# A change to a kernel

A Trainium2 kernel in raw Bass for eight cores. Each change is traced through the code before it is run; then its result is given, and at the end why.

## The inputs

From the reference program:

~~~python
D_MODEL = 1024
BATCH = 8
SEQ = 2048
DEPTH = 4
DEC_BATCH = 128
DEC_SEQ = 4
PAST_LEN = 16384
PAGE_SIZE = 128
W_A = D_MODEL
N_BLK_A = 8
BLK_A = W_A // N_BLK_A
W_B = D_MODEL
CONV_A = 4
CONV_B = 3
LRU_C = 8.0
ALPHA = (2.0 * DEPTH) ** 0.25
BETA = (8.0 * DEPTH) ** -0.25
LN_EPS = 1e-6
N_IN = 2 * W_A + 4 * W_B + 2 * D_MODEL
SPLITS = (W_A, 2 * W_A, 2 * W_A + W_B, 2 * W_A + 2 * W_B, 2 * W_A + 3 * W_B,
          2 * W_A + 4 * W_B, 2 * W_A + 4 * W_B + D_MODEL)
kernel_name = "hybrid_rglru_shortconv_adaln_deepnorm_step"
def setup_inputs(seed: int = 0) -> dict:
    key = jax.random.key(seed)
    ks = jax.random.split(key, 24)
    nrm = jax.random.normal
    f32 = jnp.float32
    a0 = jax.random.uniform(ks[12], (DEPTH, W_A), f32, 0.9, 0.999)
    return {
        "x_prompt": nrm(ks[0], (BATCH, SEQ, D_MODEL), f32),
        "x_sample": nrm(ks[1], (DEC_BATCH, DEC_SEQ, D_MODEL), f32),
        "state_rglru_h": 0.5 * nrm(ks[2], (DEPTH, DEC_BATCH, W_A), f32),
        "state_rglru_conv": nrm(ks[3], (DEPTH, DEC_BATCH, CONV_A - 1, W_A), f32),
        "state_sconv": 0.5 * nrm(ks[4], (DEPTH, DEC_BATCH, CONV_B - 1, W_B), f32),
        "c_prompt": nrm(ks[5], (BATCH, D_MODEL), f32),
        "c_sample": nrm(ks[6], (DEC_BATCH, D_MODEL), f32),
        "w_c": 0.5 * D_MODEL ** -0.5 * nrm(ks[7], (DEPTH, D_MODEL, 3 * D_MODEL), f32),
        "b_c": 0.01 * nrm(ks[8], (DEPTH, 3 * D_MODEL), f32),
        "w_in": D_MODEL ** -0.5 * nrm(ks[9], (DEPTH, D_MODEL, N_IN), f32),
        "conv_a_w": CONV_A ** -0.5 * nrm(ks[10], (DEPTH, CONV_A, W_A), f32),
        "conv_a_b": 0.01 * nrm(ks[11], (DEPTH, W_A), f32),
        "w_r": BLK_A ** -0.5 * nrm(ks[13], (DEPTH, N_BLK_A, BLK_A, BLK_A), f32),
        "b_r": 0.01 * nrm(ks[14], (DEPTH, W_A), f32),
        "w_i": BLK_A ** -0.5 * nrm(ks[15], (DEPTH, N_BLK_A, BLK_A, BLK_A), f32),
        "b_i": 0.01 * nrm(ks[16], (DEPTH, W_A), f32),
        "lru_lambda": jnp.log(a0) - jnp.log1p(-a0),
        "conv_b_w": CONV_B ** -0.5 * nrm(ks[17], (DEPTH, CONV_B, W_B), f32),
        "w_a_out": BETA * W_A ** -0.5 * nrm(ks[18], (DEPTH, W_A, D_MODEL), f32),
        "w_b_out": BETA * W_B ** -0.5 * nrm(ks[19], (DEPTH, W_B, D_MODEL), f32),
        "w_o": BETA * D_MODEL ** -0.5 * nrm(ks[20], (DEPTH, D_MODEL, D_MODEL), f32),
        "ln_g": 1.0 + 0.05 * nrm(ks[21], (DEPTH, D_MODEL), f32),
        "ln_b": 0.01 * nrm(ks[22], (DEPTH, D_MODEL), f32),
    }
~~~

## The kernel

This version passes the check below. Parts that the changes do not touch are left out, as marked.

~~~python
import contextlib
import numpy as np
import concourse.bass as bass
import concourse.mybir as mybir
from concourse.bass_utils import run_bass_kernel_spmd
F32 = mybir.dt.float32
BF16 = mybir.dt.bfloat16
AF = mybir.ActivationFunctionType
ALU = mybir.AluOpType
D = 1024
NCH = 8
DEPTH = 4
NCORES = 8
SEQ = 2048
NSB = 16
ST = 4
ALPHA = (2.0 * DEPTH) ** 0.25
# ... lines 18 to 24 stand in the diff
    def __init__(self, name, solo=False):
        self.name = name
        self.solo = solo
        self.w = None
        self.rs = []
        self.const = False
class Op:
    __slots__ = ("eng", "fn", "deps", "sem", "val", "inc", "cost", "lat", "tbl", "idx", "start", "finish", "dma", "lock", "xfer")
ENGS = ("pe", "act", "dve", "pool", "sp")
SYNC_LAT = 0.08
TBL_SWITCH = 1.3
WINDOW = 100
PRIO_Q = 0.4
HOLD = 8
class Prog:
# ... lines 40 to 48 left out
    def add(self, eng, fn, reads=(), writes=(), dma=None, cost=0.3, lat=0.0, tbl=0, lock=False, xfer=0.0):
# ... lines 50 to 62 left out
        op.cost = cost
        op.lat = lat
# ... lines 65 to 67 left out
        op.dma = dma
        op.lock = lock
        op.xfer = xfer
# ... lines 71 to 76 left out
        else:
            if dma not in self.dsem:
                self.dsem[dma] = self.stack.enter_context(self.nc.semaphore("dsem_" + dma))
                self.dcnt[dma] = 0
            self.dcnt[dma] += 16
            op.sem = self.dsem[dma]
# ... lines 83 to 99 left out
    def schedule(self):
        pend = {e: list(self.q[e]) for e in ENGS}
# ... lines 102 to 180 left out
    def emit(self):
# ... lines 182 to 207 left out
        with nc.Block() as block:
            @block.tensor
            def _(e):
                run("pe", e)
            @block.scalar
            def _(e):
                run("act", e)
            @block.vector
            def _(e):
                run("dve", e)
            @block.gpsimd
            def _(e):
                run("pool", e)
            @block.sync
            def _(e):
# ... lines 223 to 230 left out
def _build(nc, stack):
    P = Prog(nc, stack)
    def dram(name, shape, kind):
        return nc.dram_tensor(name, shape, F32, kind=kind).ap()
# ... lines 235 to 237 left out
    cvec_d = dram("cvec", [17, D], "ExternalInput")
    prm_d = dram("prm", [64, D], "ExternalInput")
    wmain_d = dram("wmain", [DEPTH * UNITS_PER_LAYER, 128, 2048], "ExternalInput")
    wc_d = dram("wc", [DEPTH * 12, 128, 2048], "ExternalInput")
    ident_d = dram("ident", [128, 128], "ExternalInput")
# ... lines 243 to 246 left out
    def sb(name, shape, dt=F32):
        return stack.enter_context(nc.sbuf_tensor(name, shape, dt))
    def grid(name):
        return [[Buf(f"{name}{c}_{n}") for n in range(3)] for c in range(NCH)]
    X = sb("X", [128, NCH, TW])
    HN = sb("HN", [128, NCH, SEQ + 64], BF16)
    YA = sb("YA", [128, NCH, TW], BF16)
    YB = sb("YB", [128, NCH, TW], BF16)
    MG = sb("MG", [128, NCH, 576], BF16)
    XB, YAB, YBB, MGB = grid("X"), grid("YA"), grid("YB"), grid("MG")
    HNB = [[Buf(f"HN{c}_{n}") for n in range(5)] for c in range(NCH)]
    WB = [sb(f"WB{i}", [128, 2048], BF16) for i in range(NWB)]
    WBB = [Buf(f"WB{i}") for i in range(NWB)]
    WG = sb("WG", [128, 2048], BF16)
    WGB = Buf("WG")
    PRM = sb("PRM", [128, NCH, 64])
    PRMB = Buf("PRM")
    SST = sb("SST", [128, NCH, 96])
    SSTB = [Buf(f"SST{c}") for c in range(NCH)]
    PST = sb("PST", [128, DEPTH, NCH, 6])
    PSTB = [[Buf(f"PST{l}_{c}") for c in range(NCH)] for l in range(DEPTH)]
    MOD = sb("MOD", [128, 2, 24, 17])
# ... lines 269 to 271 left out
    SH = sb("SH", [128, DEPTH, NCH])
    S1 = sb("S1", [128, DEPTH, NCH])
    HBR = sb("HBR", [128, DEPTH, NCH])
    HBI = sb("HBI", [128, DEPTH, NCH])
    DERB = Buf("DER")
    IDN = sb("IDN", [128, 128])
    IDNB = Buf("IDN")
    ONES = sb("ONES", [128, 128])
    ONESB = Buf("ONES")
    class Ring:
        def __init__(self, name, n, w, dt=F32):
            t = sb(name, [128, n * w], dt)
            self.t = t
            self.ap = [t[:, i * w:(i + 1) * w] for i in range(n)]
            self.b = [Buf(f"{name}{i}") for i in range(n)]
            self.n = n
            self.k = 0
        def next(self):
            i = self.k
            self.k = (i + 1) % self.n
# ... lines 292 to 298 stand in the diff
        RP[nm, "s"] = Ring("S" + nm, 1 if nm == "TAB" else n, narrow)
    RP["XAb", "p"] = Ring("PXAb", 2, 512, BF16)
    RP["XAb", "s"] = Ring("SXAb", 2, 64, BF16)
    RP["R", "p"] = Ring("PR", 1, 512)
    RP["R", "s"] = Ring("SR", 1, 64)
    RP["G", "s"] = Ring("SG", 2, 64)
    LT = sb("LT", [128, 4 * 512])
    LTA = [LT[:, i * 512:(i + 1) * 512] for i in range(4)]
    LTB = [Buf(f"LT{i}") for i in range(4)]
    lt = {"k": 0, "io": 0}
    def next_lt():
        k = lt["k"]
        lt["k"] = (k + 1) % 4
        return LTA[k], LTB[k]
    def next_io():
        k = lt["io"]
        lt["io"] = 1 - k
        return k, LT[:, k * 1024:(k + 1) * 1024], LTB[2 * k:2 * k + 2]
    STA = sb("STA", [128, 4, 12])
# ... lines 318 to 325 stand in the diff
    AXX = mybir.AxisListType.X
    PS = [stack.enter_context(nc.psum_tensor(f"PS{i}", [128, 1024], F32)) for i in range(4)]
    BANKB = [Buf(f"BANK{i}", True) for i in range(8)]
    psn = {p.name for p in PS}
    def bank(i):
        return PS[i // 2][:, (i % 2) * 512:(i % 2) * 512 + 512]
    state = {"n": 0}
    used = [0, 1, 2, 3]
    held = [0, 0, 0, 0]
    def next_pair(hold=0):
        state["n"] += 1
        n = state["n"]
        k = min((i for i in range(4) if held[i] <= n), key=lambda i: used[i])
        used[k] = n + 4
        held[k] = n + hold
        return k
    def parts(t):
        r = [(t % 2, (t % 2) * 512, 512, "p")]
        if t == 1:
            r.append((2, 1024, 64, "s"))
        return r
    def home(t, kind):
        return (t, t * 512) if kind == "p" else (4, SEQ)
    def spread(base, extra):
        out = []
        for i, x in enumerate(base):
            out += x
            out += extra.get(i, [])
# ... lines 354 to 367 stand in the diff
    plan += [("M", 0, u) for u in (0, 4, 1, 5, 2, 6, 3, 7)]
    plan += [("HE", 0, 0), ("HE", 0, 1), ("RX",)]
    for s in range(NST + 1):
        a, la = s % 4, s // 4
# ... lines 372 to 384 stand in the diff
        l = la + 1
        if l < DEPTH:
            eight = [("M", l, u) for u in (0, 4, 1, 5, 2, 6, 3, 7)]
            if l == 1:
                per = {2: eight}
            else:
                per = {0: eight[:4], 1: eight[4:]}
            per.setdefault(2, []).extend([("M", l, 8), ("M", l, 9)] if l > 1 else [])
            per[3] = [("M", l, 10), ("M", l, 11)] if l > 1 else [("M", l, u) for u in (8, 9, 10, 11)]
            for i, m in enumerate(per.get(a, [])):
                step(ex, i * 5 // 8 if s == 2 else 2 * i + 1, m)
        if s >= 2:
            if ly < DEPTH - 1:
                step(ex, -1, ("LA", y, ly))
                step(ex, 5 if s == 2 else 3, ("LB", y, ly))
            elif y < 2:
                step(ex, -1, ("LN", y, ly))
                step(ex, 5, ("Y", y))
            elif s == NST:
                step(ex, 0, ("E", 2, 0))
                step(ex, 2, ("E", 2, 1))
# ... lines 406 to 432 stand in the diff
    SCRB = [Buf(f"SCR{i}") for i in range(DEPTH * UNITS_PER_LAYER)]
    def units_of(at):
# ... lines 435 to 444 stand in the diff
    def load_unit(dst, dstB, key, t, u, reads=()):
        plain = t is not None and (t > 0 or u >= UNITS_PER_LAYER) and u % UNITS_PER_LAYER > 0
# ... lines 447 to 453 stand in the diff
        else:
            P.add("sp", lambda e: e.dma_start(out=dst[:, :], in_=scr_d[u]), reads=[SCRB[u]], writes=[dstB],
                  dma=f"wh{key}", cost=0.4, lat=2.2, xfer=1.56)
    casts = []
    def cast_unit(u, after):
        k = len(casts)
        rd = [after] + ([SCRB[casts[k - 8]]] if k >= 8 else [])
        P.add("pool", lambda e: e.dma_start(out=scr_d[u], in_=wmain_d[u]), reads=rd, writes=[SCRB[u]],
              dma=f"pc{k % 8}", cost=0.6, lat=2.2, xfer=DMA_US)
        casts.append(u)
# ... lines 464 to 477 stand in the diff
        while ws["load"] < len(seq) and ws["load"] < ws["free"] + NWB:
            j = ws["load"]
            slot = j % NWB
            load_unit(WB[slot], WBB[slot], slot, *seq[j])
            ws["load"] += 1
    def ws_get():
        ws_pump()
        i = ws["get"]
        assert i < ws["load"]
        ws["get"] += 1
        return WB[i % NWB], WBB[i % NWB]
    def ws_release(n=1):
        ws["free"] += n
        ws_pump()
# ... lines 492 to 495 left out
    TBL = {AF.Tanh: 1, AF.Exp: 1, AF.Sqrt: 2, AF.Ln: 3}
    def act(out, in_, func, reads, writes, bias=None, scale=None):
        kw = {}
        nap = 0
        if bias is not None:
            kw["bias"] = bias
            nap += 0 if isinstance(bias, float) else 1
        if scale is not None:
            kw["scale"] = scale
            nap += 0 if isinstance(scale, float) else 1
        cost = (0.05 if in_ps(in_) else 0.093) + 0.093 * nap + fs(out) * 0.000833
        return P.add("act", lambda e: e.activation(out=out, in_=in_, func=func, **kw), reads, writes,
                     cost=cost, lat=0.17, tbl=TBL.get(func, 0))
    def ew(eng, fn, out, ins, reads, writes, ptr=False, rate=0.00104):
        n = fs(out)
        sbuf_ins = sum(1 for a in ins if not in_ps(a))
        if eng == "pool":
            cost, lock = 0.1 + n * (0.00217 if len(ins) > 1 else 0.0009), True
        else:
            fast = len(ins) == 1 and sbuf_ins == 1 and rate < 0.001
            cost = 0.068 + n * rate + (0.06 if ptr else 0.0)
            lock = (len(ins) > 1 and sbuf_ins > 1) or fast
        return P.add(eng, fn, reads, writes, cost=cost, lat=0.16, lock=lock)
    def tt(eng, out, in0, in1, op, reads, writes):
        return ew(eng, lambda e: e.tensor_tensor(out=out, in0=in0, in1=in1, op=op), out, [in0, in1], reads, writes)
    def ts(eng, out, in0, s1, op0, reads, writes):
        return ew(eng, lambda e: e.tensor_scalar(out=out, in0=in0, scalar1=s1, scalar2=None, op0=op0), out, [in0],
                  reads, writes, rate=0.00052)
    def stt(out, in0, scalar, in1, op0, op1, reads, writes):
        return ew("dve", lambda e: e.scalar_tensor_tensor(out=out, in0=in0, scalar=scalar, in1=in1, op0=op0, op1=op1),
                  out, [in0, in1], reads, writes, ptr=not isinstance(scalar, float))
    def cp(eng, out, in_, reads, writes):
        if eng == "act":
            return act(out, in_, AF.Copy, reads, writes)
        return ew(eng, lambda e: e.tensor_copy(out=out, in_=in_), out, [in_], reads, writes,
                  rate=0.00104 if in_ps(in_) else 0.00052)
    def mm_group(out, pairs, reads, writes, per=None):
        def fn(e):
            ins = None
            n = len(pairs)
            for i, (l_, r_) in enumerate(pairs):
                ins = e.matmul(out, l_, r_, start=(i == 0), stop=(i == n - 1))
            return ins
        if per is None:
            per = max(0.0285, 0.0025 + fs(out) / 2400.0)
        return P.add("pe", fn, reads, writes, cost=per * len(pairs), lat=0.25)
# ... lines 542 to 550 left out
    def rows_T(src_ap, nrows, eng="sp", lat=2.2):
        k, io, iob = next_io()
        P.add(eng, lambda e: e.dma_start(out=io[:nrows, :], in_=src_ap), writes=iob, dma=f"io{k}{eng}", cost=0.1, lat=lat,
              xfer=1.6)
        pr = next_pair()
        bb = [BANKB[2 * pr], BANKB[2 * pr + 1]]
        for c in range(NCH):
            transpose(PS[pr][:, c * 128:c * 128 + nrows], io[:nrows, c * 128:(c + 1) * 128], IDN[:nrows, :nrows],
                      reads=iob + [IDNB], writes=[bb[c // 4]])
        return PS[pr], bb
# ... lines 561 to 565 left out
        pst, bb = rows_T(src, r, lat=8.0)
# ... lines 567 to 581 left out
    def rstd(h, eps):
        k = 2 * h
        act(RS[:, k:k + 2, 0:1], MV[:, k:k + 2, 1:2], AF.Sqrt, [STB[h]], [STB[h]], bias=float(eps))
        P.add("dve", lambda e: e.reciprocal(out=RS[:, k:k + 2, 0:1], in_=RS[:, k:k + 2, 0:1]), [STB[h]], [STB[h]],
              cost=0.12, lat=0.16)
# ... lines 587 to 590 left out
    def raw_x(t, tb, sl, sB):
        pr = next_pair()
        bb = [BANKB[2 * pr], BANKB[2 * pr + 1]]
# ... lines 594 to 598 left out
    def entry(t, h):
        slots = []
        for tb in (2 * h, 2 * h + 1):
            if t == 0:
# ... lines 603 to 605 left out
                key = f"st{tb}"
            else:
                k, io, sB = next_io()
                sl = io.rearrange("p (a b) -> p a b", b=512)
                key = f"io{k}"
            src = xp_d[t * 512 + tb * 128:t * 512 + tb * 128 + 128, :].rearrange("r (a b) -> r a b", b=512)
            P.add("act" if t == 0 else "sp", lambda e, sl=sl, src=src: e.dma_start(out=sl, in_=src), reads=[IDNB] + LTB if t == 0 else [], writes=sB, dma=key,
                  cost=0.5, lat=2.2, xfer=1.6)
# ... lines 614 to 653 left out
    ex = {"k": 0}
    exslots = []
    def leave(t, h):
        n, c0 = t % 2, (t % 2) * 512
        l = DEPTH - 1
        if not exslots:
            gt, bt = RP["TZ", "p"], RP["BX", "p"]
            for k, (r, row) in enumerate(((gt, 11), (bt, 12))):
                rowap = prm_d[l * 16 + row:l * 16 + row + 1, :]
                src = bass.AP(rowap.tensor, rowap.offset, [[0, 128], [1, D]])
                P.add("sp", lambda e, r=r, src=src: e.dma_start(out=r.t[:, :], in_=src), writes=r.b, dma=f"gb{k}",
                      cost=0.5, lat=2.2, xfer=1.6)
            for nm in ("XA", "TR", "TI", "A"):
                exslots.append(RP[nm, "p"])
        gt, bt = RP["TZ", "p"], RP["BX", "p"]
        prs = []
        for i in range(2):
            tb = 2 * h + i
            pr = next_pair()
# ... lines 673 to 679 stand in the diff
            tb = 2 * h + i
            pr = prs[i]
            k = ex["k"]
            ex["k"] = (k + 1) % 4
            r = exslots[k]
            o = r.t[:, :]
# ... lines 686 to 692 stand in the diff
            P.finals.append(op)
    def load_sst(l):
        pst, bb = rows_T(sst_d[l], 96)
        evict_T(pst, bb, 96, lambda c: SST[:, c:c + 4, :], lambda c: SSTB[c:c + 4])
    def store_rows(nr, src_fn, srcbufs, dst_ap):
        pr = next_pair()
        pst = PS[pr]
        bb = [BANKB[2 * pr], BANKB[2 * pr + 1]]
        for c in range(NCH):
            transpose(pst[:nr, c * 128:(c + 1) * 128], src_fn(c), IDN[:, :], reads=[srcbufs[c], IDNB],
                      writes=[bb[c // 4]])
        k, io, iob = next_io()
        for h in range(2):
            cp("act" if h else "dve", io[:nr, h * 512:(h + 1) * 512], pst[:nr, h * 512:(h + 1) * 512], [bb[h]], [iob[h]])
        op = P.add("sp", lambda e: e.dma_start(out=dst_ap, in_=io[:nr, :]), reads=iob, dma=f"so{k}", cost=0.1, lat=2.2,
                   xfer=1.6)
        P.finals.append(op)
    def store_x(t):
        for (n, c0, W, kind) in parts(t):
            xb = [XB[c][n] for c in range(NCH)]
            if kind == "p":
                for tb in range(4):
                    r0 = t * 512 + tb * 128
                    a0 = c0 + tb * 128
                    store_rows(128, lambda c, a0=a0: X[:, c, a0:a0 + 128], xb, yp_d[r0:r0 + 128, :])
# ... lines 718 to 732 stand in the diff
        evict_T(pst, bb, 64, lambda c: PRM[:, c:c + 4, :], lambda c: [PRMB])
        pr_ = next_pair()
        pb_ = [BANKB[2 * pr_]]
        for c in range(NCH):
            transpose(PS[pr_][:, c * 17:(c + 1) * 17], io[:17, c * 128:(c + 1) * 128], IDN[:17, :17],
                      reads=iob + [IDNB], writes=pb_)
        ts("dve", SCTb[:, :, :], PS[pr_][:, 0:136].rearrange("p (c r) -> p c r", r=17), 0.5, ALU.mult, pb_, [SCTB])
        for l in range(DEPTH):
            def prm_col(i):
                return PRM[:, :, l * 16 + i]
# ... lines 743 to 756 stand in the diff
        pb = [BANKB[2 * pr]]
        j0 = 2 * u
        part, cc0 = j0 // 8, j0 % 8
        for h in range(2):
            mm_group(PS[pr][:, h * 17:(h + 1) * 17],
                     [(wb[:, kc * 256 + h * 128:kc * 256 + (h + 1) * 128], SCTb[:, kc, :]) for kc in range(NCH)],
                     reads=[SCTB, wbB], writes=pb)
        ws_release(1)
        acc = PS[pr][:, 0:34].rearrange("p (c r) -> p c r", r=17)
        bias = bc_last(PRM[:, cc0:cc0 + 2, l * 16 + 13 + part], 17)
        dst = MOD[:, l % 2, j0:j0 + 2, :]
        if part == 0:
            tt("dve", dst, acc, bias, ALU.add, pb + [PRMB], [MODB[l % 2][u]])
        elif part == 1:
            stt(dst, acc, 1.0, bias, ALU.add, ALU.add, pb + [PRMB], [MODB[l % 2][u]])
        else:
            stt(dst, acc, 0.25 / ALPHA, bias, ALU.mult, ALU.add, pb + [PRMB], [MODB[l % 2][u]])
    def modb(l, j):
        return MODB[l % 2][j // 2]
    def ln_stats(n, c0, W, kind, eps):
        pr = next_pair(HOLD)
        b1, b2 = 2 * pr, 2 * pr + 1
        ps1 = bank(b1)[:, 0:W]
        ps2 = bank(b2)[:, 0:W]
        ones = ONES[:, :].bitcast(F32R)
        acc, accB = next_lt()
        for c in range(NCH):
            xs_ = X[:, c, c0:c0 + W]
            if c == 1:
                tt("dve", acc, X[:, 0, c0:c0 + W], xs_, ALU.add, [XB[0][n], XB[1][n]], [accB])
            elif c > 1 and c < NCH - 1:
                tt("dve", acc, acc, xs_, ALU.add, [accB, XB[c][n]], [accB])
# ... lines 789 to 795 stand in the diff
                      reads=[LNRB[r], ONESB], writes=[BANKB[b2]], cost=0.23, lat=0.25)
        xr = LNR[:, 0, :].bitcast(F32R)
        tt("dve", xr, acc, X[:, NCH - 1, c0:c0 + W], ALU.add, [accB, XB[NCH - 1][n]], [LNRB[0]])
        P.add("pe", lambda e: e.matmul(ps1, ones, xr, start=True, stop=True),
              reads=[LNRB[0], ONESB], writes=[BANKB[b1]], cost=0.23, lat=0.25)
        MM, MMB = RP["G", "s"].next() if kind == "s" else next_lt()
        MM = MM[:, 0:W]
        R, RB = RP["R", kind].next()
        act(MM, ps1, AF.Square, [BANKB[b1]], [MMB])
        tt("dve", R, ps2, MM, ALU.subtract, [BANKB[b2], MMB], [RB])
        act(R, R, AF.Ln, [RB], [RB], bias=float(eps), scale=1.0)
        act(R, R, AF.Exp, [RB], [RB], scale=-0.5)
        for c in range(NCH):
            xs_ = X[:, c, c0:c0 + W]
            tt("dve", xs_, xs_, ps1, ALU.subtract, [XB[c][n], BANKB[b1]], [XB[c][n]])
        return R, RB
    def ln_s(eps):
        pr = next_pair(1)
        b1, b2 = 2 * pr, 2 * pr + 1
        ps1, ps2 = bank(b1)[:, 0:64], bank(b2)[:, 0:64]
        ones = ONES[:, :].bitcast(F32R)
        xb = [XB[c][2] for c in range(NCH)]
        xs_ = X[:, :, 1024:1088]
# ... lines 819 to 829 stand in the diff
        act(MM, ps1, AF.Square, [BANKB[b1]], [MMB])
        tt("dve", R, ps2, MM, ALU.subtract, [BANKB[b2], MMB], [RB])
        act(R, R, AF.Ln, [RB], [RB], bias=float(eps), scale=1.0)
        act(R, R, AF.Exp, [RB], [RB], scale=-0.5)
        tt("dve", xs_, xs_, bc_mid(ps1, NCH), ALU.subtract, xb + [BANKB[b1]], xb)
        return R, RB, xs_, xb
    def ln_in_s(l):
        R, RB, xs_, xb = ln_s(LN_EPS)
        t, tB = next_lt()
        t3 = t.rearrange("p (c w) -> p c w", w=64)
        tt("dve", t3, xs_, bc_mid(R, NCH), ALU.mult, xb + [RB], [tB])
        tt("dve", v4(t), v4(t), bc_last(MOD[:, l % 2, 8:16, 1:17], ST), ALU.mult,
           [tB] + [modb(l, 8 + c) for c in range(NCH)], [tB])
        hn = HN[:, :, SEQ:SEQ + 64].rearrange("p c (b t) -> p c b t", t=ST)
        tt("dve", hn, v4(t), bc_last(MOD[:, l % 2, 0:8, 1:17], ST), ALU.add,
           [tB] + [modb(l, c) for c in range(NCH)], [HNB[c][4] for c in range(NCH)])
    def ln_out_s(l):
        R, RB, xs_, xb = ln_s(LN_EPS / (ALPHA * ALPHA))
        tt("dve", xs_, xs_, bc_mid(R, NCH), ALU.mult, xb + [RB], xb)
        tt("dve", xs_, xs_, bc_last(PRM[:, :, l * 16 + 11], 64), ALU.mult, xb + [PRMB], xb)
        tt("dve", xs_, xs_, bc_last(PRM[:, :, l * 16 + 12], 64), ALU.add, xb + [PRMB], xb)
    def ln_in(l, t, n, c0, W):
        R, RB = ln_stats(n, c0, W, "p", LN_EPS)
        for c in range(NCH):
            q, qB = next_lt()
            xs_ = X[:, c, c0:c0 + W]
# ... lines 856 to 858 left out
    def ln_out(l, n, c0, W, kind):
        R, RB = ln_stats(n, c0, W, kind, LN_EPS / (ALPHA * ALPHA))
        for c in range(NCH):
            xs_ = X[:, c, c0:c0 + W]
# ... lines 863 to 865 left out
    def wcol(wb, kc, o):
        return wb[:, kc * 256 + o * 128:kc * 256 + (o + 1) * 128]
    def proj2(wb, wbB, one, two, W):
        pr = next_pair()
        ids = (2 * pr, 2 * pr + 1)
        for o in range(2):
            s_, sB, n, c0 = two if o else one
# ... lines 873 to 875 left out
    def p1_stage1(l, c, t, n, c0, W, kind, wA, w1, w2):
# ... lines 877 to 881 left out
        TZ, TZB = RP["TZ", kind].next()
        BX, BXB = RP["BX", kind].next()
# ... lines 884 to 887 left out
        A, AB = RP["A", kind].next()
# ... lines 889 to 943 left out
        pr = next_pair()
# ... lines 945 to 951 left out
        act(A, TR, AF.Exp, [TRB, DERB], [AB], bias=SH[:, l, c:c + 1], scale=SH[:, l, c:c + 1])
        act(XA, TR, AF.Exp, [TRB, DERB], [XAB], bias=S1[:, l, c:c + 1], scale=S1[:, l, c:c + 1])
        return (l, c, n, c0, W, kind, (TZ, TZB), (XA, XAB), (TR, TRB), (TI, TIB), (A, AB))
    def p1_stage2(cx):
        l, c, n, c0, W, kind, (TZ, TZB), (XA, XAB), (TR, TRB), (TI, TIB), (A, AB) = cx
        act(XA, XA, AF.Sqrt, [XAB], [XAB], bias=0.25, scale=-0.25)
        tt("pool", TI, TI, XA, ALU.mult, [TIB, XAB], [TIB])
        if kind == "p":
            P.add("dve", lambda e: e.tensor_tensor_scan(
                out=TR, data0=A, data1=TI, initial=PST[:, l, c, 0:1], op0=ALU.mult, op1=ALU.add),
                [AB, TIB, PSTB[l][c]], [TRB], cost=0.13 + W * 0.00208, lat=0.16, lock=True)
            cp("pool", PST[:, l, c, 0:1], TR[:, W - 1:W], [TRB], [PSTB[l][c]])
        else:
            S, SB_ = SST, SSTB[c]
            Av, Tv = v3(A, ST), v3(TI, ST)
            h0 = S[:, c, 0:16].rearrange("p (b o) -> p b o", o=1)
            tmpv = v3(XA[:, 0:16], 1)
            tt("dve", tmpv, Av[:, :, 0:1], h0, ALU.mult, [AB, SB_, XAB], [XAB])
            tt("dve", Tv[:, :, 0:1], Tv[:, :, 0:1], tmpv, ALU.add, [TIB, XAB], [TIB])
            P.add("dve", lambda e: e.memset(Av[:, :, 0:1], 0.0), [], [AB], cost=0.1, lat=0.1)
            P.add("dve", lambda e: e.tensor_tensor_scan(
                out=TR, data0=A, data1=TI, initial=0.0, op0=ALU.mult, op1=ALU.add),
                [AB, TIB], [TRB], cost=0.13 + W * 0.00208, lat=0.16, lock=True)
# ... lines 975 to 984 stand in the diff
                for cx in pend[kind]:
                    p1_stage2(cx)
                pend[kind] = []
    m1 = {}
    def mgo(kind):
        return (0, 0) if kind == "p" else (512, 2)
    sq = {}
    def atom_b(t, l, j, second):
        wb, wbB = ws_get()
        y, yB = (YB, YBB) if second else (YA, YAB)
        n, c0, W, kind = parts(t)[0]
        hn, h0_ = home(t, "p")
        (o, oB), (g, gB) = proj2(wb, wbB, (y, yB, n, c0), (HN, HNB, hn, h0_), W)
        T, TB = RP["TAB", kind].next()
        act(T, g, AF.Tanh, [gB], [TB], scale=0.5)
        stt(T, T, 1.0, o, ALU.add, ALU.mult, [TB, oB], [TB])
        if second:
            M, MB = m1.pop(kind)
# ... lines 1003 to 1023 left out
    def atom_p3(t, l, jj):
        wo, woB = ws_get()
        n, c0, W, kind = parts(t)[0]
        pr = next_pair()
        for o in range(2):
            j = 2 * jj + o
            po = bank(2 * pr + o)[:, 0:W]
            pB = BANKB[2 * pr + o]
            mm_group(po, [(wcol(wo, kc, o), MG[:, kc, 0:W]) for kc in range(NCH)],
                     reads=[woB] + [MGB[kc][0] for kc in range(NCH)], writes=[pB])
            xs_ = X[:, j, c0:c0 + W]
            stt(xs_, po, MOD[:, l % 2, 16 + j, 0:1], xs_, ALU.mult, ALU.add,
                [pB, modb(l, 16 + j), XB[j][n]], [XB[j][n]])
        if t == 1:
            if jj == 0:
                sq["o"] = next_pair(5)
            pr = sq["o"]
            pB = BANKB[2 * pr]
            for o in range(2):
                mm_group(bank(2 * pr)[:, (2 * jj + o) * 64:(2 * jj + o) * 64 + 64],
                         [(wcol(wo, kc, o), MG[:, kc, 512:576]) for kc in range(NCH)],
                         reads=[woB] + [MGB[kc][2] for kc in range(NCH)], writes=[pB])
            if jj == 3:
                tq, tqB = next_lt()
                xb = [XB[c][2] for c in range(NCH)]
                xs_ = X[:, :, 1024:1088]
                tt("dve", v4(tq), v4(bank(2 * pr)), bc_last(MOD[:, l % 2, 16:24, 1:17], ST), ALU.mult,
# ... lines 1051 to 1056 stand in the diff
    for at in plan:
        k = at[0]
        if k == "IN":
            inputs()
        elif k == "W":
            cast_unit(at[1], lastw[0])
        elif k == "XL":
            get_x(at[1], at[2])
        elif k == "X":
            load_x(at[1])
        elif k == "Y":
            store_x(at[1])
        elif k == "M":
            mod_unit(at[1], at[2])
# ... lines 1071 to 1086 stand in the diff
        elif k == "XS":
            load_xs()
        elif k == "H":
            entry(at[1], at[2])
        elif k == "HE":
            entry_evict(at[1], at[2], hs[at[1], at[2]])
        elif k == "E":
            leave(at[1], at[2])
        elif k in ("LN", "LA", "LB"):
            for (n, c0, W, kind) in parts(at[1]):
                if kind == "s":
                    if k != "LB":
                        ln_out_s(at[2])
                    if k != "LA" and at[2] < DEPTH - 1:
                        ln_in_s(at[2] + 1)
                    continue
                if k != "LB":
# ... lines 1104 to 1110 stand in the diff
        elif k == "SO":
            l_ = at[1]
            store_rows(96, lambda c: SST[:, c, :], SSTB, sso_d[l_])
        elif k == "PO":
            l_ = at[1]
            store_rows(6, lambda c: PST[:, l_, c, :], PSTB[l_], pst_d[l_])
    est = P.schedule()
    print(f"[kernel] scheduled: est {est:.0f} us, ops={P.nops}")
    P.emit()
# ... lines 1120 to 1122 left out
def _pack_weights(w_c, w_in, w_r, w_i, w_a_out, w_b_out, w_o):
    wmain = np.empty((DEPTH * UNITS_PER_LAYER, 128, 2048), np.float32)
    wc = np.empty((DEPTH * 12, 128, 2048), np.float32)
    ar = np.arange(128)
    for l in range(DEPTH):
        base = l * UNITS_PER_LAYER
# ... lines 1129 to 1134 left out
        for c in range(8):
            cc = c * 128 + ar
# ... lines 1137 to 1139 left out
        for j in range(8):
            jj = j * 128 + ar
# ... lines 1142 to 1154 left out
def kernel(x_prompt, x_sample, state_rglru_h, state_rglru_conv, state_sconv, c_prompt, c_sample,
# ... lines 1156 to 1196 left out
    R = res.results
# ... lines 1198 to 1207 left out
~~~

## The check

Each version is built for the chip and then run in the instruction-level simulator with its race detector on. The run must end, and the outputs must be finite and agree with the reference within bounds. A version can fail by a data race, a semaphore race, a deadlock, NaN or inf, wrong values, a read of memory that it has not written, or a refusal by the build. The simulator fills memory that was never written with NaN and refuses most reads of bytes that still belong to an earlier tile.

## Change 1, to the kernel above

~~~diff
--- before.py
+++ after.py
@@ -18,7 +18,7 @@
 LN_EPS = 1e-6
 UNITS_PER_LAYER = 45
 TW = 1088
-NWB = 6
+NWB = 7
 DMA_US = 3.3
 class Buf:
     __slots__ = ("name", "w", "rs", "const", "solo")
@@ -292,7 +292,7 @@
             return self.ap[i], self.b[i]
     RP = {}
     for nm, n in (("AX", 2), ("TZ", 2), ("BX", 2), ("TBZ", 2), ("XA", 2), ("TR", 2), ("TI", 2), ("A", 2), ("CB", 1),
-                  ("TAB", 3)):
+                  ("TAB", 2)):
         wide = 516 if nm in ("AX", "CB") else 512
         narrow = {"AX": 112, "CB": 96, "TAB": 128}.get(nm, 64)
         RP[nm, "p"] = Ring("P" + nm, n, wide)
@@ -318,8 +318,8 @@
     MV = sb("MV", [128, 4, 2])
     RS = sb("RS", [128, 4, 2])
     STB = [Buf(f"ST{i}") for i in range(2)]
-    LNR = sb("LNR", [128, 2, 512])
-    LNRB = [Buf(f"LNR{i}") for i in range(2)]
+    LNR = sb("LNR", [128, 1, 512])
+    LNRB = [Buf("LNR0")]
     SQF = sb("SQF", [128, 2, 512])
     SQFB = [Buf(f"SQF{i}") for i in range(2)]
     F32R = mybir.dt.float32r
@@ -354,14 +354,11 @@
         return out
     NST = 4 * DEPTH
     cast = {}
-    for l in range(1, DEPTH):
-        us = [l * UNITS_PER_LAYER + i for i in range(1, UNITS_PER_LAYER)]
-        if l == 1:
-            where = [(2 + i // 16, i % 16 // 2) for i in range(32)] + [(4, i * NCH // 12) for i in range(12)]
-        else:
-            where = [(4 * l - 3 + i // 11, (i % 11) * NCH // 11) for i in range(44)]
-        for u, w in zip(us, where):
-            cast.setdefault(w, []).append(("W", u))
+    us = [l * UNITS_PER_LAYER + i for l in range(1, DEPTH) for i in range(1, UNITS_PER_LAYER)]
+    for s, m in zip(range(2, 13), (9, 12, 13, 13, 13, 13, 12, 12, 12, 12, 11)):
+        for i in range(m):
+            cast.setdefault((s, i * NCH // m), []).append(("W", us.pop(0)))
+    assert not us
     def step(ex, j, *atoms):
         ex[j] = ex.get(j, []) + list(atoms)
     plan = [("IN",), ("H", 0, 0), ("H", 0, 1)]
@@ -372,13 +369,15 @@
         b, lb = (s - 1) % 4, (s - 1) // 4
         y, ly = (s - 2) % 4, (s - 2) // 4
         ex = {}
-        if s < 3:
+        if s == 0:
+            step(ex, 0, ("H", 1, 0))
+            step(ex, 2, ("HE", 1, 0), ("H", 1, 1))
+            step(ex, 4, ("HE", 1, 1))
+            step(ex, 4, ("XS",), ("LN0",))
+        elif s < 3:
             step(ex, 0, ("H", s + 1, 0))
             step(ex, 2, ("HE", s + 1, 0), ("H", s + 1, 1))
             step(ex, 4, ("HE", s + 1, 1))
-        if s == 0:
-            step(ex, 4, ("XS",), ("LN0",))
-            pass
         if s == 1:
             for i in range(4):
                 step(ex, i + 1, ("M", 0, 8 + i))
@@ -406,27 +405,34 @@
         if s > 2 and lb == 0:
             step(ex, 6, ("X", b))
         elif s > 2:
-            for c in range(NCH):
+            for c in range(0, NCH, 2):
                 step(ex, c, ("XL", b, c))
         if a == 0 and la < DEPTH:
-            step(ex, 6, ("SL", la))
+            step(ex, 1 if la == 0 else 6, ("SL", la))
         if a == 2:
             step(ex, 6, ("SO", la))
+        if s > 0 and s % 4 == 1 and la < DEPTH - 1:
+            step(ex, 0, ("DR", la + 1))
         if a == 0 and s > 0:
             step(ex, 4, ("PO", la - 1))
         if a == 0 and la < DEPTH:
             plan += [("G", a, la)]
         plan += ex.get(-1, [])
         for j in range(NCH):
-            if s < NST:
+            if s == 0:
+                plan += [("A", 0, 0, j)] if j < 6 else [("A2", 0, j)]
+            elif s == 1:
+                plan += [("A", 1, 0, j)] if j < 6 else []
+            elif s < NST:
                 plan += [("A", a, la, j)]
             if s > 0:
                 plan += [("BA", b, lb, j), ("BB", b, lb, j)]
             plan += cast.get((s, j), [])
             plan += ex.get(j, [])
-        if s > 0:
+        if s == NST:
+            plan += [("PH",)]
+        elif s > 0:
             plan += [("P3", b, lb, jj) for jj in range(4)]
-    plan += [("E", 3, 0), ("E", 3, 1)]
     xsc_d = nc.dram_tensor("xsc", [4, 128, NCH * 512], F32, kind="Internal").ap()
     XSCB = [[Buf(f"XSC{i}_{c}") for c in range(NCH)] for i in range(4)]
     scr_d = nc.dram_tensor("scr", [DEPTH * UNITS_PER_LAYER, 128, 2048], BF16, kind="Internal").ap()
@@ -435,10 +441,14 @@
         k = at[0]
         if k == "M":
             return [(None, at[1] * 12 + at[2])]
+        if k == "A2":
+            return [(0, at[1] * UNITS_PER_LAYER + 1 + 3 * at[2] + i) for i in range(3)]
         if k == "A":
             return [(at[1], at[2] * UNITS_PER_LAYER + 1 + 3 * at[3] + i) for i in range(3)]
         if k in ("BA", "BB"):
             return [(at[1], at[2] * UNITS_PER_LAYER + 25 + 2 * at[3] + (k == "BB"))]
+        if k == "PH":
+            return [(3, (DEPTH - 1) * UNITS_PER_LAYER + 41 + i) for i in range(4)]
         if k == "P3":
             return [(at[1], at[2] * UNITS_PER_LAYER + 41 + at[3])]
         return []
@@ -447,7 +457,7 @@
         if not plain:
             srcd = wc_d[u] if t is None else wmain_d[u]
             P.add("pool", lambda e: e.dma_start(out=dst[:, :], in_=srcd), reads=reads, writes=[dstB],
-                  dma=f"wb{key}", cost=0.6, lat=2.2, xfer=DMA_US)
+                  dma=f"wb{key}", cost=0.6, lat=4.5, xfer=DMA_US)
             if t == 0 and u % UNITS_PER_LAYER > 0:
                 P.add("sp", lambda e: e.dma_start(out=scr_d[u], in_=dst[:, :]), reads=[dstB], writes=[SCRB[u]],
                       dma=f"ws{key}", cost=0.4, lat=2.2, xfer=1.56)
@@ -464,14 +474,18 @@
     lastx = {}
     def put_x(t, c):
         n, c0 = t % 2, (t % 2) * 512
-        P.add("sp", lambda e: e.dma_start(out=xsc_d[t][:, c * 512:(c + 1) * 512], in_=X[:, c, c0:c0 + 512]),
-              reads=[XB[c][n]] + ([XSCB[lastx[c]][c]] if c in lastx else []), writes=[XSCB[t][c]], dma=f"xp{c}",
-              cost=0.2, lat=2.2, xfer=0.8)
+        cc = (c, c + 1)
+        P.add("pool", lambda e: e.dma_start(out=xsc_d[t][:, c * 512:c * 512 + 1024].rearrange("p (c w) -> p c w", w=512),
+                                            in_=X[:, c:c + 2, c0:c0 + 512]),
+              reads=[XB[k][n] for k in cc] + ([XSCB[lastx[c]][c]] if c in lastx else []), writes=[XSCB[t][k] for k in cc],
+              dma=f"xp{c}", cost=0.6, lat=3.0, xfer=1.6)
         lastx[c] = t
     def get_x(t, c):
         n, c0 = t % 2, (t % 2) * 512
-        P.add("sp", lambda e: e.dma_start(out=X[:, c, c0:c0 + 512], in_=xsc_d[t][:, c * 512:(c + 1) * 512]),
-              reads=[XSCB[t][c]], writes=[XB[c][n]], dma=f"xg{c}", cost=0.2, lat=4.0, xfer=0.8)
+        cc = (c, c + 1)
+        P.add("pool", lambda e: e.dma_start(out=X[:, c:c + 2, c0:c0 + 512],
+                                            in_=xsc_d[t][:, c * 512:c * 512 + 1024].rearrange("p (c w) -> p c w", w=512)),
+              reads=[XSCB[t][k] for k in cc], writes=[XB[k][n] for k in cc], dma=f"xg{c}{n}", cost=0.6, lat=4.0, xfer=1.6)
     seq = [u for at in plan for u in units_of(at)]
     ws = {"load": 0, "get": 0, "free": 0}
     def ws_pump():
@@ -673,7 +687,7 @@
             prs.append(pr)
             for c in range(NCH):
                 transpose(PS[pr][:, c * 128:(c + 1) * 128], X[:, c, c0 + tb * 128:c0 + tb * 128 + 128], IDN[:, :],
-                          reads=[XB[c][n], IDNB], writes=[BANKB[2 * pr + c // 4]])
+                          reads=[XH[c][h] if t == 3 else XB[c][n], IDNB], writes=[BANKB[2 * pr + c // 4]])
             stats([bank(2 * pr + q) for q in range(2)], h, i, [BANKB[2 * pr], BANKB[2 * pr + 1]])
         rstd(h, LN_EPS / (ALPHA * ALPHA))
         for i in range(2):
@@ -686,7 +700,7 @@
             act(o, PS[pr][:, :], AF.Identity, [BANKB[2 * pr], BANKB[2 * pr + 1], STB[h]], r.b,
                 bias=RS[:, tb, 1:2], scale=RS[:, tb, 0:1])
             tt("dve", o, o, gt.t[:, :], ALU.mult, r.b + gt.b, r.b)
-            tt("pool", o, o, bt.t[:, :], ALU.add, r.b + bt.b, r.b)
+            tt("dve" if (t == 3 and h == 1) else "pool", o, o, bt.t[:, :], ALU.add, r.b + bt.b, r.b)
             r0 = t * 512 + tb * 128
             op = P.add("sp", lambda e, o=o, r0=r0: e.dma_start(out=yp_d[r0:r0 + 128, :], in_=o), reads=r.b,
                        dma=f"ex{k}", cost=0.5, lat=2.2, xfer=1.6)
@@ -718,15 +732,15 @@
             else:
                 store_rows(64, lambda c: X[:, c, c0:c0 + 64], xb, ys_d)
     def inputs():
-        P.add("sp", lambda e: e.dma_start(out=IDN[:, :], in_=ident_d), writes=[IDNB], dma="misc", cost=0.1, lat=2.2)
+        P.add("sp", lambda e: e.dma_start(out=IDN[:, :], in_=ident_d), writes=[IDNB], dma="misc", cost=0.5, lat=2.2)
+        k, io, iob = next_io()
+        P.add("act", lambda e: e.dma_start(out=io[:17, :], in_=cvec_d), writes=iob, dma="cv", cost=0.5, lat=2.2)
+        pst, bb = rows_T(prm_d, 64)
         P.add("pool", lambda e: e.memset(ONES[:, :], 1.0 / D), writes=[ONESB])
         P.add("act", lambda e: e.activation(out=ONES[:, :].bitcast(F32R), in_=ONES[:, :], func=AF.Copy),
               [ONESB], [ONESB])
         P.add("pool", lambda e: e.memset(PST[:, :, :, :], 0.0),
-              writes=[PSTB[l][c] for l in range(DEPTH) for c in range(NCH)])
-        k, io, iob = next_io()
-        P.add("sp", lambda e: e.dma_start(out=io[:17, :], in_=cvec_d), writes=iob, dma="cv", cost=0.1, lat=2.2)
-        pst, bb = rows_T(prm_d, 64)
+              writes=[PSTB[l][c] for l in range(DEPTH) for c in range(NCH)] + [WGB] + WBB)
         sc_ = SQF[:17, :, :].rearrange("p a b -> p (a b)")
         act(sc_, io[:17, :], AF.Tanh, iob, SQFB, scale=0.5)
         stt(io[:17, :], sc_, 1.0, io[:17, :], ALU.add, ALU.mult, iob + SQFB, iob)
@@ -743,14 +757,15 @@
             act(S1[:, l, :], prm_col(7), AF.Exp, [PRMB], [DERB], scale=-1.0)
         for l in range(DEPTH):
             act(S1[:, l, :], S1[:, l, :], AF.Ln, [DERB], [DERB], bias=1.0)
-        for l in range(DEPTH):
-            ts("dve", SH[:, l, :], S1[:, l, :], -4.0, ALU.mult, [DERB], [DERB])
-            ts("dve", S1[:, l, :], S1[:, l, :], -8.0, ALU.mult, [DERB], [DERB])
-            ts("dve", HBR[:, l, :], PRM[:, :, l * 16 + 5], 0.5, ALU.mult, [PRMB], [DERB])
-            ts("dve", HBI[:, l, :], PRM[:, :, l * 16 + 6], 0.5, ALU.mult, [PRMB], [DERB])
-            ts("dve", PRM[:, :, l * 16 + 15], PRM[:, :, l * 16 + 15], 0.25 / ALPHA, ALU.mult, [PRMB], [PRMB])
+        derive(0)
         for b in [PRMB, DERB, IDNB, ONESB, SCTB]:
             b.const = True
+    def derive(l):
+        ts("dve", SH[:, l, :], S1[:, l, :], -4.0, ALU.mult, [DERB], [DERB])
+        ts("dve", S1[:, l, :], S1[:, l, :], -8.0, ALU.mult, [DERB], [DERB])
+        ts("dve", HBR[:, l, :], PRM[:, :, l * 16 + 5], 0.5, ALU.mult, [PRMB], [DERB])
+        ts("dve", HBI[:, l, :], PRM[:, :, l * 16 + 6], 0.5, ALU.mult, [PRMB], [DERB])
+        ts("dve", PRM[:, :, l * 16 + 15], PRM[:, :, l * 16 + 15], 0.25 / ALPHA, ALU.mult, [PRMB], [PRMB])
     def mod_unit(l, u):
         wb, wbB = ws_get()
         pr = next_pair()
@@ -789,7 +804,7 @@
             k = c % 2
             act(SQF[:, k, :], xs_, AF.Square, [XB[c][n]], [SQFB[k]])
             if k == 1:
-                r = (c // 2) % 2
+                r = 0
                 sq = LNR[:, r, :].bitcast(F32R)
                 tt("dve", sq, SQF[:, 0, :], SQF[:, 1, :], ALU.add, SQFB, [LNRB[r]])
                 P.add("pe", lambda e, c=c, sq=sq: e.matmul(ps2, ones, sq, start=(c == 1), stop=(c == NCH - 1)),
@@ -819,11 +834,11 @@
         sq = SQF[:, 0, :].rearrange("p (c w) -> p c w", w=64)
         act(sq, xs_, AF.Square, xb, [SQFB[0]])
         for v_, vB, ps, b, k in ((xs_, xb, ps1, b1, 0), (sq, [SQFB[0]], ps2, b2, 1)):
-            m1_, m_ = SQF[:, 1, k * 64:k * 64 + 64], LNR[:, k, 0:64].bitcast(F32R)
+            m1_, m_ = SQF[:, 1, k * 64:k * 64 + 64], LNR[:, 0, k * 64:k * 64 + 64].bitcast(F32R)
             P.add("dve", lambda e, m1_=m1_, v_=v_: e.reduce_sum(out=m1_, in_=v_.rearrange("p c w -> p w c"), axis=AXX),
                   vB, [SQFB[1]], cost=0.6, lat=0.16)
-            cp("dve", m_, m1_, [SQFB[1]], [LNRB[k]])
-            P.add("pe", lambda e, m_=m_, ps=ps: e.matmul(ps, ones, m_, start=True, stop=True), reads=[LNRB[k], ONESB],
+            cp("dve", m_, m1_, [SQFB[1]], [LNRB[0]])
+            P.add("pe", lambda e, m_=m_, ps=ps: e.matmul(ps, ones, m_, start=True, stop=True), reads=[LNRB[0], ONESB],
                   writes=[BANKB[b]], cost=0.11, lat=0.25)
         MM, MMB = RP["G", "s"].next()
         R, RB = RP["R", "s"].next()
@@ -975,10 +990,11 @@
             cp("pool", h0, v3(TR, ST)[:, :, ST - 1:ST], [TRB], [SB_])
         tt("pool", YA[:, c, c0:c0 + W], TR, TZ, ALU.mult, [TRB, TZB], [YAB[c][n]])
     pend = {"p": [], "s": []}
-    def atom_a(t, l, c):
+    def atom_a(tiles, l, c):
         wA, w1, w2 = ws_get(), ws_get(), ws_get()
-        for (n, c0, W, kind) in parts(t):
-            pend[kind].append(p1_stage1(l, c, t, n, c0, W, kind, wA, w1, w2))
+        for t in tiles:
+            for (n, c0, W, kind) in parts(t):
+                pend[kind].append(p1_stage1(l, c, t, n, c0, W, kind, wA, w1, w2))
         ws_release(3)
         if len(pend["p"]) == 2:
             for kind in ("p", "s"):
@@ -1051,6 +1067,29 @@
                    [pB] + [modb(l, 16 + j) for j in range(NCH)], [tqB])
                 tt("dve", xs_, xs_, tq.rearrange("p (c w) -> p c w", w=64), ALU.add, [tqB] + xb, xb)
         ws_release(1)
+    XH = [[Buf(f"XH{c}_{h}") for h in range(2)] for c in range(NCH)]
+    JK = sb("JK", [128, 2])
+    JKB = Buf("JK")
+    def last_p3():
+        t, l = 3, DEPTH - 1
+        c0 = (t % 2) * 512
+        wos = [ws_get() for _ in range(4)]
+        act(JK[:, :], IDN[:, 0:2], AF.Sqrt, [MGB[NCH - 1][0]], [JKB])
+        for h in range(2):
+            for jj in range(4):
+                wo, woB = wos[jj]
+                pr = next_pair()
+                for o in range(2):
+                    j = 2 * jj + o
+                    po = bank(2 * pr + o)[:, 0:256]
+                    pB = BANKB[2 * pr + o]
+                    mm_group(po, [(wcol(wo, kc, o), MG[:, kc, h * 256:h * 256 + 256]) for kc in range(NCH)],
+                             reads=[woB] + [MGB[kc][0] for kc in range(NCH)], writes=[pB])
+                    xs_ = X[:, j, c0 + h * 256:c0 + h * 256 + 256]
+                    stt(xs_, po, MOD[:, l % 2, 16 + j, 0:1], xs_, ALU.mult, ALU.add,
+                        [pB, modb(l, 16 + j), XB[j][t % 2]], [XH[j][h]])
+            leave(t, h)
+        ws_release(4)
     def gate_weights(t, l):
         load_unit(WG, WGB, "g", 0, l * UNITS_PER_LAYER)
     lastw = [IDNB]
@@ -1071,16 +1110,23 @@
         elif k == "G":
             gate_weights(at[1], at[2])
         elif k == "A":
-            atom_a(at[1], at[2], at[3])
+            atom_a((at[1],), at[2], at[3])
             lastw[0] = YBB[at[3]][at[1] % 2]
+        elif k == "A2":
+            atom_a((0, 1), at[1], at[2])
+            lastw[0] = YBB[at[2]][0]
         elif k == "BA":
             atom_b(at[1], at[2], at[3], False)
         elif k == "BB":
             atom_b(at[1], at[2], at[3], True)
+        elif k == "PH":
+            last_p3()
         elif k == "P3":
             atom_p3(at[1], at[2], at[3])
         elif k == "LN0":
             ln_in_s(0)
+        elif k == "DR":
+            derive(at[1])
         elif k == "RX":
             for tb, sl, sB in raw:
                 raw_x(0, tb, sl, sB)
@@ -1104,7 +1150,7 @@
                     ln_out(at[2], n, c0, W, kind)
                 if k != "LA" and at[2] < DEPTH - 1:
                     ln_in(at[2] + 1, at[1], n, c0, W)
-                    for c_ in range(NCH):
+                    for c_ in range(0, NCH, 2):
                         put_x(at[1], c_)
         elif k == "SL":
             load_sst(at[1])
~~~

### Trace

1. The hunks in order.
 - NWB 6 to 7: one more WB tile, with semaphores wb6, ws6 and wh6.
 - Ring TAB 3 to 2; LNR 2 rows to 1.
 - Casts respread over s=2..12.
 - Plan: SL earlier for layer 0, XL in pairs, new DR, A2 and PH atoms, the trailing E(3,h) gone.
 - units_of gains A2 and PH; one latency estimate changes.
 - put_x and get_x move to pool, two chunks per DMA, get semaphore `xg{c}{n}`.
 - leave reads XH for t==3; one add moves to dve.
 - inputs reordered; its memset also names WGB and WBB; derive split per layer.
 - ln_stats and ln_s use LNRB[0] only; atom_a takes a tuple of tiles.
 - last_p3, XH and JK are new; put_x loops over even c.

2. Space. WB adds 2048*2 = 4096 B per partition. TAB "p" gives back 512*4 = 2048 and LNR another 2048. The "s" TAB ring has one slot either way. JK adds 8 B, so growth is 8 B plus any padding. Some allocations are left out, so no absolute total is formed.

3. Do two TAB slots suffice? `T, TB = RP["TAB", kind].next()` runs once in BA and once in BB, and BB does `m1.pop(kind)`. In the printed lines at most BA's T and BB's T are live together. The next BA takes the first slot as a tracked write, after BB's reads. The rest of atom_b is left out.

4. LNR with one row. In ln_stats c=1, 3, 5, 7 each write LNRB[0] and a matmul reads it. The write at c=3 names the same Buf, so it follows c=1's matmul; xr follows c=7's. In ln_s the k=0 and k=1 columns differ but share LNRB[0]. This only serializes.

5. Casts: is any unit read before it is written? The sum 9+12+13*4+12*4+11 = 132 = 3*44, over 11 steps.
 - Layer 1: s=2 gives 1..9, s=3 10..21, s=4 22..34, s=5 35..44 and three of layer 2. A at s=4, j=7 needs 22..24, cast at j=0, 0, 1. BB at s=5, j=7 needs 40, cast i=5, at 40//13 = 3. P3's 44 is i=9, at 72//13 = 5. Prefetch is seven units, with at least five consumed per j, so 44 is loaded no earlier than j=7.
 - Layer 2: 1..3, 4..16, 17..29, 30..41 by s=8, and 42..44 at s=9, j=0, 0, 1. A needs 1..24 at s=8.
 - Layer 3: 1..9 at s=9, 10..21, 22..33, and 34..44 at s=12; the B atoms start at s=13.
 Every cast is added before its load. The semaphore `pc{k % 8}` stays ordered by `SCRB[casts[k - 8]]`.

6. A2. At s=0, j=0..5 run A on tile 0, which empties pend three times. At j=6, tiles (0, 1) append p, p, s; len(pend["p"]) is 2 and all are flushed. Tile 0's scan result is copied to PST before tile 1's scan reads it. At s=1, six A atoms make three more pairs. Units per A2 are 1+3c..3+3c with t=0, so they load from wmain and store to scr, which tiles 2 and 3 read. HN for tile 1 is ready: HE(1,1), XS and LN0 sit at j=4, before j=6.

7. SST must be present for A2's "s" part. `step(ex, 1 if la == 0 else 6, ("SL", la))` places it at j=1. Does its `next_io()` overwrite an io slot that H(1,0) filled at j=0 and HE(1,0) still needs at j=2? H takes both slots for its two blocks, and SL writes one as a tracked later write. If HE re-read that slot, tile 1 would be wrong but finite. The body of entry after the load, and entry_evict, are left out, so whether the slot is consumed inside entry is not visible. This stays open without printed evidence of a fault.

8. derive. DR(1), DR(2) and DR(3) run at s=1, 5 and 9. Layer 1's A starts at s=4, layer 2's at 8, layer 3's at 12. Column 15 is the mod bias of part 2 (13+2), used by units 8..11 at s=3, from s=6 and from s=10, each after its derive. Are writes to Bufs already marked const hazardous? Even if readers were unrecorded, the writes touch only layer l's columns, which nothing before has read except the Ln in `inputs` and the derive itself. S1's Ln results precede derive(0). How add treats const is left out.

9. inputs. cvec takes io 0 and prm io 1, as before, but cvec goes through the act queue. The Tanh names iob, so it waits for that DMA. The memset merely orders the first weight loads after it; no ws_get precedes IN.

10. put_x and get_x. XL at j=0, 2, 4, 6 covers chunks 0..7. The put at s'=4l+t+2 precedes the get at s'+3. The get writes `[XB[k][n] for k in cc]`; half n was last used by the tile two earlier, put or stored at step s-1. y and b have opposite parity, so LN at step s reads the other half. The Trainium skill's DMA page states that DMAs through one engine are not ordered and only the full semaphore count proves landing. Puts on `xp{c}` are chained by reading `XSCB[lastx[c]][c]`. Gets on `xg{c}{n}` are separated by the P3 stt that reads and writes XB. Partition stays in dim 0 in both patterns, and the inner runs are 512 elements.

11. last_p3. Four ws_get calls fit in seven slots, and PH's units 41..44 end seq. For each h, `stt` reads XB[j][1], so it follows get_x, and writes columns c0+h*256..+255 under XH[j][h]. leave(3, h) transposes tb = 2h, 2h+1, exactly those columns, reading XH[c][h]. The h=1 stt touches other bytes than h=0's transposes. The matmul output is 256 fp32 in one bank, and BANKB names it.

12. JK. The Sqrt reads IDN without IDNB. IDN was loaded at the start, and act's own entry DMAs for t=0 list IDNB, so the act queue has already waited on it. The inputs are 0 and 1, so the results are finite. JK is only written.

13. The leave order. E(2,0) and E(2,1) sit at s=16, j=0 and 2, before PH, and the rings XA, TR, TI, A are idle since no A atom runs there. The four exslots rotate with tracked Bufs. Moving the add to dve keeps `r.b + bt.b`.

14. Semaphores. Seven WB slots add three; xp falls from eight to four and xg stays at eight. The count falls by one.

15. Weighing. No printed line gives a certain fault. The open risk is step 7, whose symptom would be wrong values; the hidden const handling is a lesser one. The riskiest new access is the half-tile stt under XH beside the paired get_x, closed by `XB[j][t % 2]` in its reads and `XH[c][h]` in leave. The forecast is a pass, with wrong values as the likeliest alternative.

Verdict before the run: it passes the check (chance of passing: 76 in 100).

### Result

The version passed the check.

## Why change 1 passed

A near version failed with a semaphore race:

~~~text
SemaphoreRace: DVE (I-31359) waits for semaphore $153 dsem_xg4 >= 160, which can be met by Pool (I-35564) (incremented it to 160) and also by Pool (I-35794) (incremented it to 176): on hardware the wait may pass after either.
~~~

From that version to this one (the hunks that bear on the fault; 10 others are left out):

~~~diff
--- before.py
+++ after.py
@@ -485,5 +486,5 @@
         P.add("pool", lambda e: e.dma_start(out=X[:, c:c + 2, c0:c0 + 512],
                                             in_=xsc_d[t][:, c * 512:c * 512 + 1024].rearrange("p (c w) -> p c w", w=512)),
-              reads=[XSCB[t][k] for k in cc], writes=[XB[k][n] for k in cc], dma=f"xg{c}", cost=0.6, lat=4.0, xfer=1.6)
+              reads=[XSCB[t][k] for k in cc], writes=[XB[k][n] for k in cc], dma=f"xg{c}{n}", cost=0.6, lat=4.0, xfer=1.6)
     seq = [u for at in plan for u in units_of(at)]
     ws = {"load": 0, "get": 0, "free": 0}
~~~

The weak place is the pair of X reloads sharing a completion semaphore. In the near version every reload of chunks 4 and 5 used `dma=f"xg{c}"`, whichever half of X it wrote. Each adds 16. `("XL", b, c)` runs for s=5 to 16, so 160 is likely the tenth reload (s=14, tile 1, half 1) and 176 the eleventh (s=15, tile 2, half 0).

They write different `XB[k][n]`, so those Bufs do not make the eleventh wait for DVE's use of the tenth. At s=15, y=1 and ly=3, so no `LB` and no put from the Pool queue stands between them either. The DVE wait, likely the P3 `stt`, could be met by either increment, as the message says.

The rule is in the message. The Trainium skill's DMA page states the hazard behind it: two DMAs in flight on one semaphore can satisfy a wait before the earlier has landed.

With `dma=f"xg{c}{n}"` the next reload on a semaphore overwrites the same half, so `writes=[XB[k][n] for k in cc]` orders it after the P3 `stt` that reads and writes `XB[j][n]`. Six reloads reach 96 on each.

The starting kernel also shared `xg{c}` between halves, but issued reloads on sp. The order of DMAs in that queue does not by itself order their increments; waits made in that queue before a later reload was issued may have protected it, but the printed lines do not prove this.

The trace in hindsight. The forecast was right. Step 10 decided it: "Gets on `xg{c}{n}` are separated by the P3 stt that reads and writes XB" is the real reason, though it did not work out what a shared `xg{c}` would allow. The recounts hold: 132 casts, 8 B of growth, one semaphore fewer, casts ahead of loads.

Step 7 rested on left-out lines of entry and entry_evict, step 3 on the rest of atom_b, step 8 on how add treats const Bufs. The pass settles these for the simulated run only as far as races and the bounds go: no race came from the io slot, two TAB slots or the split derive, and the outputs agreed with the reference within bounds. It settles nothing about a chip, which was not run.

To carry over. When DMA loads into alternating halves share a completion semaphore, and especially when they move to another queue, check that each later load on that semaphore is ordered after the consumer's wait for the earlier one or after the increments which that wait counted, including in the last rounds where intervening stores drop out.
